# A change to a kernel

A Trainium2 kernel in Tile for eight cores. Each change is traced through the code before it is run; then its result is given, and at the end why.

## The inputs

From the reference program:

~~~python
D_MODEL = 2048
BATCH = 1
SEQ = 256
DEPTH = 2
N_EVEN = (DEPTH + 1) // 2
N_ODD = DEPTH // 2
RMS_EPS = 1e-6
HG_HEADS = 8
HG_KDIM = 128
HG_VDIM = D_MODEL // 2 // HG_HEADS
HG_CHUNK = 64
HG_K_TOTAL = HG_HEADS * HG_KDIM
HG_V_TOTAL = HG_HEADS * HG_VDIM
SB_HEADS = 8
SB_HEAD_DIM = D_MODEL // 2 // SB_HEADS
SB_BLOCK = 128
SB_TOTAL = SB_HEADS * SB_HEAD_DIM
AB_SIZES = (HG_K_TOTAL, HG_K_TOTAL, HG_V_TOTAL, HG_V_TOTAL, SB_TOTAL, SB_TOTAL, SB_TOTAL)
AB_IN_DIM = sum(AB_SIZES)
AB_SPLITS = tuple(int(v) for v in np.cumsum(AB_SIZES)[:-1])
MIX_WIDTH = HG_V_TOTAL + SB_TOTAL
POOL_WINDOWS = (2, 4, 8, 16)
N_POOL_GROUPS = len(POOL_WINDOWS)
POOL_GROUP = D_MODEL // N_POOL_GROUPS
FFN_HIDDEN = -(-8 * D_MODEL // (3 * 256)) * 256
kernel_name = 'hgrn2_stickbreak_pool_hybrid'
_drawn_inputs = setup_float32
def setup_float32(seed: int = 0) -> dict:
    key = jax.random.key(0)
    ks = jax.random.split(key, 14)
    f32 = jnp.float32
    nrm = lambda k, shape, fan_in: jax.random.normal(k, shape, f32) * (fan_in ** -0.5)
    return {
        'x': jax.random.normal(ks[0], (BATCH, SEQ, D_MODEL), f32),
        'mix_norm': 1.0 + 0.02 * jax.random.normal(ks[1], (DEPTH, D_MODEL), f32),
        'ffn_norm': 1.0 + 0.02 * jax.random.normal(ks[2], (DEPTH, D_MODEL), f32),
        'final_norm': 1.0 + 0.02 * jax.random.normal(ks[3], (D_MODEL,), f32),
        'ab_w_in': nrm(ks[4], (N_EVEN, D_MODEL, AB_IN_DIM), D_MODEL),
        'lb_logits': 0.1 * jax.random.normal(ks[5], (N_EVEN + 1, HG_K_TOTAL), f32),
        'hg_out_norm': 1.0 + 0.02 * jax.random.normal(ks[6], (N_EVEN, HG_VDIM), f32),
        'ab_w_out': nrm(ks[7], (N_EVEN, MIX_WIDTH, D_MODEL), MIX_WIDTH),
        'pool_w': nrm(ks[8], (N_ODD, N_POOL_GROUPS, POOL_GROUP, POOL_GROUP), POOL_GROUP),
        'pool_scale': 1.0 + 0.02 * jax.random.normal(ks[9], (N_ODD, D_MODEL), f32),
        'ffn_w_gate': nrm(ks[10], (DEPTH, D_MODEL, FFN_HIDDEN), D_MODEL),
        'ffn_w_up': nrm(ks[11], (DEPTH, D_MODEL, FFN_HIDDEN), D_MODEL),
        'ffn_w_down': nrm(ks[12], (DEPTH, FFN_HIDDEN, D_MODEL), FFN_HIDDEN),
    }
def setup_float32(seed=0):
    import zlib
    import numpy as np
    out = dict(_drawn_inputs(seed))
    spreads = {}
    factors = {'mix_norm': 2.741,
     'ffn_norm': 3.272,
     'final_norm': 2.939,
     'lb_logits': 8.0,
     'hg_out_norm': 6.301,
     'pool_scale': 4.78}
    for name, (base, spread) in spreads.items():
        noise = np.random.default_rng([zlib.crc32(name.encode()), seed]).standard_normal(out[name].shape)
        drawn = base * np.exp(spread * noise) if base else spread * noise
        out[name] = __import__('jax').numpy.asarray(drawn.astype(out[name].dtype))
    for name, factor in factors.items():
        out[name] = (out[name] * factor).astype(out[name].dtype)
    return out
def setup_inputs():
    return {k: jnp.asarray(v).astype(jnp.bfloat16) for k, v in setup_float32(0).items()}
~~~

## The kernel

This version passes the check below. Lines that stand in the diff are not repeated here, as marked.

~~~python
import numpy as np
import ml_dtypes
import concourse.bass as bass
from concourse import mybir
BF = mybir.dt.bfloat16
F32 = mybir.dt.float32
U16 = mybir.dt.uint16
ALU = mybir.AluOpType
ACT = mybir.ActivationFunctionType
AX = mybir.AxisListType
D = 2048
EPS = 1e-6
FMIN = 2.75e-5
ALL8 = ("core_a", "core_b", "hbm")
def input_shard_spec():
    return {
        "ab_w_out": (None, None, ALL8),
        "ffn_norm": (None, ALL8),
        "final_norm": (ALL8,),
        "lb_logits": (None, ALL8),
        "pool_w": (None, ("core_a", "core_b"), None, "hbm"),
# ... lines 22 to 28 stand in the diff
    ident = np.eye(128, dtype=np.float32)
    neg = np.where(i[:, None] >= i[None, :], -1e9, 0.0)
    cb = np.concatenate([ident, neg], axis=1).astype(ml_dtypes.bfloat16)
    upper = -(i[:, None] >= i[None, :]).astype(np.float32)
    cf = np.concatenate([upper, -np.ones((128, 128)), np.ones((128, 128)), ident], axis=1).astype(np.float32)
    mask = (i[:, None] <= i[None, :]).astype(np.uint16)
    band = np.zeros((4, 128, 3, 128), np.float32)
    for g, w in enumerate((2, 4, 8, 16)):
        d = i[None, :] - i[:, None]
        inw = (d >= 0) & (d < w)
        band[g, :, 0] = inw / np.minimum(i + 1, w)[None, :] - ident
        band[g, :, 1] = inw / w - ident
        band[g, :, 2] = (d + 128 < w) / w
    return cb, cf, mask, band
def kernel(tc, ins, outs):
    nc = tc.nc
    out = outs[0]
    cb_np, cf_np, mask_np, band_np = _constants()
    cb_d = nc.inline_tensor(cb_np, name="cb_d")
    cf_d = nc.inline_tensor(cf_np, name="cf_d")
    mask_d = nc.inline_tensor(mask_np, name="mask_d")
# ... lines 50 to 78 stand in the diff
        hmask = cp.tile([128, 128], U16, name="hmask")
# ... lines 80 to 132 stand in the diff
            nc.vector.tensor_scalar(mx, mx, -1.0, None, op0=ALU.mult)
            nc.scalar.activation(e0, pf[:, 20:21], ACT.Exp, bias=mx)
            nc.scalar.activation(e1, pf[:, 21:22], ACT.Exp, bias=mx)
# ... lines 136 to 290 stand in the diff
                for m in range(2):
                    nc.vector.tensor_scalar(pay[:, 128 * m:128 * m + 128], px[:, m, :], pf[:, gcol + m:gcol + m + 1], None, op0=ALU.mult)
                pss = ps([128, 1])
                for m in range(2):
# ... lines 295 to 300 stand in the diff
                return rstd_of(ss[:], name)
            def outproj(h):
                px = ps([128, 2, 128])
                for m in range(2):
                    nc.tensor.matmul(px[:, m, :], xo[:, h, 128 * m:128 * m + 128], ident, start=True, stop=False)
                    for r in range(8):
                        for a in range(2):
# ... lines 308 to 373 stand in the diff
                bs = tp.tile([128, 2, 128], BF, name="bs")
                nc.vector.tensor_scalar(bs[:, 0, :], band[:, h, :], rs4[h][:], None, op0=ALU.mult)
                if h == 1:
                    nc.vector.tensor_scalar(bs[:, 1, :], band[:, 2, :], rs4[0][:], None, op0=ALU.mult)
                pq_ = ps([128, 4, 128])
                for c in range(4):
                    sl = slice(128 * (c % 2), 128 * (c % 2) + 128)
                    nc.tensor.matmul(pq_[:, c, :], xg[h][:, c // 2, sl], bs[:, 0, :], start=True, stop=h == 0)
                    if h == 1:
                        nc.tensor.matmul(pq_[:, c, :], xg[0][:, c // 2, sl], bs[:, 1, :], start=False, stop=True)
                pl = tp.tile([128, 4, 128], BF, name="pl")
                nc.vector.tensor_copy(pl[:, 0:2], pq_[:, 0:2])
                nc.scalar.copy(pl[:, 2:4], pq_[:, 2:4])
                px = ps([128, 2, 128])
                for m in range(2):
                    nc.tensor.matmul(px[:, m, :], x2[h][:, 128 * m:128 * m + 128], ident, start=True, stop=False)
                    for c in range(4):
# ... lines 391 to 417 stand in the diff
~~~

## The check

Each version is built for the chip and then run in the instruction-level simulator with its race detector on. The run must end, and the outputs must be finite and agree with the reference within bounds. A version can fail by a data race, a semaphore race, a deadlock, NaN or inf, wrong values, a read of memory that it has not written, or a refusal by the build. The simulator fills memory that was never written with NaN and refuses most reads of bytes that still belong to an earlier tile. Tile gives a tile its slot at its first write; tiles of one tag take their slots in the order in which the code first writes them, while other ready work may be reordered; a deadlock over slots is found when the kernel is built. The race detector takes semaphore waits and drains, with what follows from them, as order. Queue order serves between TensorE's matmuls and transposes, except in the row-tile case below; on another engine it does not order a compute instruction's write after an earlier compute instruction's read, whatever the distance. It also counts as data races, when nothing orders them, two engines on one PSUM bank and 32-partition quadrant, reads included; two matmuls from different row tiles of one tiling mode into one bank and quadrant; and two Pool instructions in which different Q7 cores both read or both write the same 16 partitions, the cores being counted from each operand's start partition. A wait on an engine's compute instruction covers its earlier compute instructions. Most reads of SBUF or PSUM bytes last written under another tensor's name are refused, padding included.

## Change 1, to the kernel above

~~~diff
--- before.py
+++ after.py
@@ -22,7 +22,8 @@
         "pool_scale": (None, ALL8),
         "ffn_w_gate": (None, None, ALL8),
         "ffn_w_up": (None, None, ALL8),
-        "ffn_w_down": (None, None, ALL8),
+        "ffn_w_down": (None, ALL8, None),
+        "ab_w_in": (None, None, ALL8),
     }
 def _constants():
     i = np.arange(128)
@@ -50,29 +51,41 @@
     band_d = nc.inline_tensor(band_np, name="band_d")
     pid = nc.sync.partition_id()
     pid_v = nc.vector.partition_id()
+    pid_a = nc.scalar.partition_id()
     import contextlib
     with contextlib.ExitStack() as es:
         cp = es.enter_context(tc.sbuf_pool(name="cp", bufs=1))
         tp = es.enter_context(tc.sbuf_pool(name="tp", bufs=2))
         pp = es.enter_context(tc.psum_pool(name="pp", bufs=8))
+        early_stack = es.enter_context(contextlib.ExitStack())
+        ep = early_stack.enter_context(tc.sbuf_pool(name="ep", bufs=1))
+        w = ep.tile([128, 16, 896], BF, name="w")
+        at = early_stack.enter_context(tc.sbuf_pool(name="at", bufs=2))
         def ps(shape, dt=F32):
             return pp.tile(shape, dt, name="ps", tag="ps")
+        inflight = []
+        def wload(out_, in_):
+            d = nc.sync.dma_start(out=out_, in_=in_)
+            if len(inflight) >= 3:
+                tc.add_manual_dep(d.ins, inflight[-3].ins.name,
+                                  mybir.DependencyInfo(mybir.DependencyClass.Sync, mybir.DependencyReason.DATA), reason="pace")
+            inflight.append(d)
         x = ins["x"][0]
         cb = cp.tile([128, 256], BF, name="cb")
         nc.scalar.dma_start(out=cb[:], in_=cb_d[:, :])
         ident, negm = cb[:, 0:128], cb[:, 128:256]
-        prm = cp.tile([32, 128], BF, name="prm")
+        xs = [ep.tile([128, D], BF, name=f"xs{h}", tag=f"xs{h}") for h in range(2)]
+        nc.sync.dma_start(out=xs[0][:], in_=x[0:128, :])
+        prm = ep.tile([32, 128], BF, name="prm")
         nc.scalar.dma_start(out=prm[0:16, :], in_=ins["mix_norm"][0].rearrange("(a b) -> a b", b=128))
         nc.scalar.dma_start(out=prm[16:20, :], in_=ins["ffn_norm"].rearrange("l (a b) -> (l a) b", b=128))
         nc.scalar.dma_start(out=prm[20:22, :], in_=ins["lb_logits"][:, :])
         nc.scalar.dma_start(out=prm[22:23, :], in_=ins["hg_out_norm"][:, :])
-        xs = [cp.tile([128, D], BF, name=f"xs{h}", tag=f"xs{h}") for h in range(2)]
-        for h in range(2):
-            nc.sync.dma_start(out=xs[h][:], in_=x[128 * h:128 * h + 128, :])
-        w = cp.tile([128, 16, 7, 128], BF, name="w", tag="wA")
-        wv = ins["ab_w_in"][0].rearrange("(k p) (s h c) -> p k s h c", p=128, s=7, h=8)
-        for k in range(16):
-            nc.sync.dma_start(out=w[:, k], in_=wv[:, k, :, bass.ds(pid, 1), :].rearrange("p s h c -> p (s h) c"))
+        wv = ins["ab_w_in"][0].rearrange("(k p) n -> p k n", p=128)
+        for k in range(0, 16, 2):
+            nc.sync.dma_start(out=w[:, k:k + 2, :], in_=wv[:, k:k + 2, :])
+            if k == 8:
+                nc.sync.dma_start(out=xs[1][:], in_=x[128:256, :])
         cf = cp.tile([128, 512], F32, name="cf")
         nc.sync.dma_start(out=cf[:], in_=cf_d[:, :])
         upper, nones, ones_f, ident_f = (cf[:, 128 * i:128 * i + 128] for i in range(4))
@@ -80,53 +93,56 @@
         nc.sync.dma_start(out=hmask[:], in_=mask_d[:, :])
         xo = cp.tile([128, 2, 256], BF, name="xo")
         nc.sync.dma_start(out=xo[:], in_=x.rearrange("(h t) d -> t h d", h=2)[:, :, bass.ds(pid * 256, 256)])
-        wo = cp.tile([128, 16, 256], BF, name="wo")
-        nc.sync.dma_start(out=wo[:], in_=ins["ab_w_out"][0].rearrange("(k p) n -> p k n", p=128))
-        def load_gu(l):
-            t = cp.tile([128, 16, 2, 704], BF, name=f"gu{l}", tag="gu")
-            for k in range(0, 16, 2):
+        wo = ep.tile([128, 16, 256], BF, name="wo")
+        for k in range(0, 16, 8):
+            wload(wo[:, k:k + 8], ins["ab_w_out"][0].rearrange("(k p) n -> p k n", p=128)[:, k:k + 8])
+        def load_gu(l, tiles):
+            lo = cp.tile([128, 16, 2, 64], BF, name=f"gul{l}", tag="gul")
+            for c in range(8):
                 for i, n in enumerate(("ffn_w_gate", "ffn_w_up")):
-                    nc.sync.dma_start(out=t[:, k:k + 2, i, :], in_=ins[n][l].rearrange("(k p) n -> p k n", p=128)[:, k:k + 2, :])
-            lo = cp.tile([128, 16, 2, 64], BF, name=f"gul{l}", tag="gul")
-            for k in range(0, 16, 4):
-                nc.vector.tensor_copy(lo[:, k:k + 4], t[:, k:k + 4, :, 640:704])
-            return t, lo
-        def load_wd(l, tag):
-            t = cp.tile([128, 44, 256], BF, name=f"wd{l}", tag=tag)
-            v = ins["ffn_w_down"][l].rearrange("(r q) n -> r q n", r=8)
-            for r in range(8):
-                nc.sync.dma_start(out=t[:, 5 * r:5 * r + 5, :], in_=v[r, 0:640, :].rearrange("(j p) n -> p j n", p=128))
-            vl = ins["ffn_w_down"][l].rearrange("(i two q) n -> two q i n", i=4, two=2)
+                    wload(tiles[c][:, :, i, :], ins[n][l].rearrange("(k p) n -> p k n", p=128)[:, 2 * c:2 * c + 2, :])
+                nc.vector.tensor_copy(lo[:, 2 * c:2 * c + 2], tiles[c][:, :, :, 640:704])
+            return tiles, lo
+        def load_wd(l, t):
+            v = ins["ffn_w_down"][l]
+            for j in range(5):
+                for n in range(1):
+                    wload(t[:, 2048 * j:2048 * j + 2048], v[128 * j:128 * j + 128, :])
             for two in range(2):
-                nc.sync.dma_start(out=t[64 * two:64 * two + 64, 40:44, :], in_=vl[two, 640:704, :, :])
+                wload(t[64 * two:64 * two + 64, 10240:11264], v[640:704, 1024 * two:1024 * two + 1024])
             return t
-        gu0 = load_gu(0)
-        wd0 = load_wd(0, "wA")
-        band = cp.tile([128, 3, 128], F32, name="band")
-        nc.sync.dma_start(out=band[:], in_=band_d[bass.ds(pid // 2, 1), :, :, :].rearrange("o p a b -> p (o a) b"))
-        pw = cp.tile([128, 4, 256], BF, name="pw")
-        nc.sync.dma_start(out=pw[:], in_=ins["pool_w"][0, 0].rearrange("(c p) n -> p c n", p=128))
-        prow = cp.tile([128, 3, 256], BF, name="prow")
-        nc.sync.dma_start(out=prow[:, 0, :], in_=ins["mix_norm"][1:2, bass.ds(pid * 256, 256)].partition_broadcast(128))
-        nc.sync.dma_start(out=prow[:, 1, :], in_=ins["pool_scale"][0:1, :].partition_broadcast(128))
-        nc.sync.dma_start(out=prow[:, 2, :], in_=ins["final_norm"].rearrange("(a b) -> a b", a=1).partition_broadcast(128))
+        gu0 = load_gu(0, [cp.tile([128, 2, 2, 704], BF, name=f"gu0{c}") for c in range(8)])
         G1 = [cp.tile([128, 8, 258], BF, name=f"G1{h}") for h in range(2)]
         G2 = [cp.tile([128, 8, 258], BF, name=f"G2{h}") for h in range(2)]
         G4, G5, G7 = G1, G2, G1
-        GA = [[cp.tile([128, 8, 384], BF, name=f"GA{h}{s}") for s in range(2)] for h in range(2)]
-        shared = [t[:] for t in G1 + G2 + GA[0] + GA[1]]
-        with tc.collective(replica_groups=[list(range(8))], shared_outs=shared, sems=18) as cc:
+        RS = [cp.tile([128, 2048], BF, name=f"RS{h}") for h in range(2)]
+        PR = [cp.tile([128, 8, 128], BF, name=f"PR{h}") for h in range(2)]
+        shared = [t[:] for t in G1 + G2 + RS + PR]
+        with tc.collective(replica_groups=[list(range(8))], shared_outs=shared, sems=16) as cc:
             sems = iter(cc.sems)
             def send(dst, src):
                 s = next(sems)
                 n = cc.remote_dma_broadcast_einops(dst[:].bitcast(F32), src.bitcast(F32), remote_sem=s, repeat="R p f -> S p R f")
                 cc.wait_inc(s, n, acquire=[dst[:]])
+            def scatter(dst, src):
+                s = next(sems)
+                n = cc.remote_dma_broadcast_einops(dst, src, remote_sem=s, rearrange="R p S f -> S p R f")
+                cc.wait_inc(s, n, acquire=[dst])
+            onesb = cp.tile([128, 128], BF, name="onesb")
+            nc.vector.memset(onesb[:], 1.0)
+            stg = [ep.tile([128, 8, 128], BF, name=f"stg{h}") for h in range(2)]
+            atts = [ep.tile([128, 128], BF, name=f"atts{h}") for h in range(2)]
+            pay1 = [ep.tile([128, 258], BF, name=f"pay1{h}") for h in range(2)]
+            for h in range(2):
+                nc.gpsimd.memset(stg[h][:], 0.0)
+                nc.gpsimd.memset(atts[h][:], 0.0)
+                nc.gpsimd.memset(pay1[h][:, 256:258], 0.0)
             pt = ps([128, 32], BF)
             nc.tensor.transpose(pt[:, 0:23], prm[0:23, :], ident[0:23, 0:23])
             pf = cp.tile([128, 32], F32, name="pf")
             nc.vector.tensor_copy(pf[:, 0:23], pt[:, 0:23])
             sc = cp.tile([128, 16], F32, name="sc")
-            mx, e0, e1, sm, lb, bb, aa, nb2, hb, ca, hgn, epsv, mhalf = (sc[:, i:i + 1] for i in range(13))
+            mx, e0, e1, sm, lb, ob, nob, ca, epsv, mhalf = (sc[:, i:i + 1] for i in range(10))
             nc.vector.memset(epsv, EPS)
             nc.vector.memset(mhalf, -0.5)
             nc.vector.tensor_tensor(mx, pf[:, 20:21], pf[:, 21:22], op=ALU.max)
@@ -136,155 +152,172 @@
             nc.vector.tensor_tensor(sm, e0, e1, op=ALU.add)
             nc.vector.reciprocal(sm, sm)
             nc.vector.tensor_tensor(lb, e0, sm, op=ALU.mult)
-            nc.vector.scalar_tensor_tensor(bb, e1, 0.5, sm, op0=ALU.mult, op1=ALU.mult)
-            nc.vector.tensor_tensor(aa, lb, bb, op=ALU.add)
-            nc.vector.tensor_scalar(nb2, bb, -0.5, None, op0=ALU.mult)
-            nc.vector.tensor_scalar(hb, bb, 0.5, None, op0=ALU.mult)
-            nc.vector.tensor_scalar(ca, aa, -1.0, FMIN, op0=ALU.mult, op1=ALU.add)
-            nc.vector.tensor_scalar(hgn, pf[:, 22:23], 0.5, None, op0=ALU.mult)
-            onesb = cp.tile([128, 128], BF, name="onesb")
-            nc.vector.memset(onesb[:], 1.0)
-            khat = [cp.tile([128, 8, 128], BF, name=f"khat{h}") for h in range(2)]
-            for h in range(2):
-                nc.gpsimd.memset(khat[h][:], 0.0)
-            atts = [cp.tile([128, 128], BF, name=f"atts{h}") for h in range(2)]
-            for h in range(2):
-                nc.gpsimd.memset(atts[h][:], 0.0)
+            nc.vector.tensor_tensor(ob, e1, sm, op=ALU.mult)
+            nc.vector.tensor_scalar(nob, ob, -1.0, None, op0=ALU.mult)
+            nc.vector.tensor_scalar(ca, lb, -1.0, FMIN, op0=ALU.mult, op1=ALU.add)
+            hgn = pf[:, 22:23]
             def rstd_of(ssq, name):
-                ms = tp.tile([128, 1], F32, name="ms" + name)
+                ms = tp.tile([128, 1], F32, name="ms" + name, tag="ms")
                 nc.vector.tensor_scalar(ms[:], ssq, 1.0 / D, EPS, op0=ALU.mult, op1=ALU.add)
                 r = cp.tile([128, 1], F32, name="rstd" + name)
                 nc.gpsimd.tensor_tensor(r[:], ms[:], mhalf, op=ALU.pow)
                 return r
-            hT = cp.tile([128, 16, 256], BF, name="hT", tag="hT")
-            for h in range(2):
+            hT = [ep.tile([128, 16, 128], BF, name=f"hT{h}") for h in range(2)]
+            def norm_x(h):
                 sq = tp.tile([128, 2], F32, name="sqx")
-                junk = cp.tile([128, 1024], BF, name="junk")
-                junk2 = cp.tile([128, 1024], BF, name="junk2")
+                junk = ep.tile([128, 1024], BF, name="junk", tag="khat0")
+                junk2 = ep.tile([128, 1024], BF, name="junk2", tag="khat1")
                 nc.scalar.activation(junk[:], xs[h][:, 0:1024], ACT.Square, accum_out=sq[:, 0:1])
                 nc.vector.scalar_tensor_tensor(junk2[:], xs[h][:, 1024:2048], 1.0, xs[h][:, 1024:2048], op0=ALU.mult, op1=ALU.mult, accum_out=sq[:, 1:2])
                 ss = tp.tile([128, 1], F32, name="ssx")
                 nc.vector.tensor_tensor(ss[:], sq[:, 0:1], sq[:, 1:2], op=ALU.add)
                 r = rstd_of(ss[:], f"x{h}")
-                nc.vector.tensor_scalar(xs[h][:], xs[h][:], r[:], None, op0=ALU.mult)
+                nc.vector.tensor_scalar(xs[h][:, 0:1024], xs[h][:, 0:1024], r[:], None, op0=ALU.mult)
+                nc.scalar.activation(xs[h][:, 1024:2048], xs[h][:, 1024:2048], ACT.Copy, scale=r[:])
                 for c0 in range(0, 16, 8):
                     pt = ps([128, 8, 128], BF)
                     for c in range(8):
                         nc.tensor.transpose(pt[:, c, :], xs[h][:, 128 * (c0 + c):128 * (c0 + c) + 128], ident)
                     for c in range(8):
-                        dst = hT[:, c0 + c, 128 * h:128 * h + 128]
+                        dst = hT[h][:, c0 + c, :]
                         if c % 2:
                             nc.scalar.activation(dst, pt[:, c, :], ACT.Copy, scale=pf[:, c0 + c:c0 + c + 1])
                         else:
                             nc.vector.tensor_scalar(dst, pt[:, c, :], pf[:, c0 + c:c0 + c + 1], None, op0=ALU.mult)
-            pq, pfa, pg, pqb, pkb, piv0, piv1 = (ps([128, 256]) for _ in range(7))
-            for k in range(16):
-                st, sp_ = k == 0, k == 15
-                for t, s in ((pfa, 1), (pq, 0), (pg, 3), (pqb, 4), (pkb, 5)):
-                    nc.tensor.matmul(t[:], w[:, k, s, :], hT[:, k, :], start=st, stop=sp_)
-                for h, t in enumerate((piv0, piv1)):
-                    nc.tensor.matmul(t[:], hT[:, k, 128 * h:128 * h + 128], w[:, k, 2:7:4, :], start=st, stop=sp_)
-            thf = cp.tile([128, 256], F32, name="thf")
-            nc.scalar.activation(thf[:], pfa[:], ACT.Tanh, scale=0.5)
-            tq = cp.tile([128, 256], F32, name="tq")
-            nc.scalar.activation(tq[:], pq[:], ACT.Tanh, scale=0.5)
-            tg = cp.tile([128, 256], F32, name="tg")
-            nc.scalar.activation(tg[:], pg[:], ACT.Tanh, scale=0.5)
-            tb = cp.tile([128, 256], F32, name="tb")
-            nc.vector.tensor_scalar(tb[:], thf[:], bb, ca, op0=ALU.mult, op1=ALU.max)
-            lf = cp.tile([128, 256], F32, name="lf")
-            nc.scalar.activation(lf[:], tb[:], ACT.Ln, bias=aa)
-            kk = cp.tile([128, 256], F32, name="kk")
-            nc.vector.tensor_scalar(kk[:], thf[:], nb2, hb, op0=ALU.mult, op1=ALU.add)
-            qs = cp.tile([128, 256], F32, name="qs")
-            nc.vector.scalar_tensor_tensor(qs[:], tq[:], 1.0, pq[:], op0=ALU.add, op1=ALU.mult)
-            gs = cp.tile([128, 256], F32, name="gs")
-            nc.vector.scalar_tensor_tensor(gs[:], tg[:], 1.0, pg[:], op0=ALU.add, op1=ALU.mult)
-            nc.vector.tensor_scalar(gs[:], gs[:], hgn, None, op0=ALU.mult)
-            qb = cp.tile([128, 256], BF, name="qb")
-            nc.scalar.mul(qb[:], pqb[:], 128.0 ** -0.5)
-            kb = cp.tile([128, 256], BF, name="kb")
-            nc.vector.tensor_copy(kb[:], pkb[:])
-            iv = [cp.tile([128, 256], BF, name=f"iv{h}") for h in range(2)]
-            nc.scalar.copy(iv[0][:], piv0[:])
-            nc.vector.tensor_copy(iv[1][:], piv1[:])
-            pay1 = [cp.tile([128, 258], BF, name=f"pay1{h}") for h in range(2)]
-            for h in range(2):
-                nc.gpsimd.memset(pay1[h][:, 256:258], 0.0)
-            gc = [cp.tile([128, 128], F32, name=f"gc{h}") for h in range(2)]
-            ekk = cp.tile([128, 2, 8, 128], F32, name="ekk", tag="hT")
-            def hgrn(h):
-                ek = ekk[:, h]
-                t0 = 128 * h
+            slot_v = [nc.vector.snap((pid_v * 7 + j) % 8) for j in range(7)]
+            slot_a = [nc.scalar.snap((pid_a * 7 + j) % 8) for j in range(7)]
+            def evac(h, j, p):
+                if j % 2:
+                    nc.scalar.copy(stg[h][:, bass.ds(slot_a[j], 1), :], p[:].unsqueeze(1))
+                else:
+                    nc.vector.tensor_copy(stg[h][:, bass.ds(slot_v[j], 1), :], p[:].unsqueeze(1))
+            def proj(h):
+                if h == 0:
+                    pj = [ps([128, 128]) for j in range(7)]
+                    for k in range(16):
+                        for j in range(7):
+                            nc.tensor.matmul(pj[j][:], w[:, k, 128 * j:128 * j + 128], hT[h][:, k, :], start=k == 0, stop=k == 15)
+                    for j in range(7):
+                        evac(h, j, pj[j])
+                else:
+                    for j in range(7):
+                        p = ps([128, 128])
+                        for k in range(16):
+                            nc.tensor.matmul(p[:], w[:, k, 128 * j:128 * j + 128], hT[h][:, k, :], start=k == 0, stop=k == 15)
+                        evac(h, j, p)
+                scatter(PR[h][:], stg[h][:])
+            rslot_v = [nc.vector.snap((pid_v + 8 * s) // 7) for s in range(7)]
+            kkg = [ep.tile([128, 128], F32, name=f"kk{h}") for h in range(2)]
+            gc = [ep.tile([128, 128], F32, name=f"gc{h}") for h in range(2)]
+            iv = [ep.tile([128, 2, 128], BF, name=f"iv{h}") for h in range(2)]
+            kbs = [ep.tile([128, 128], BF, name=f"kbs{h}") for h in range(2)]
+            def section(h, s):
+                return PR[h][:, bass.ds(rslot_v[s], 1), :]
+            def unpack(h):
+                qk = at.tile([128, 128], BF, name="qk")
+                nc.vector.tensor_scalar(qk[:].unsqueeze(1), section(h, 4), 128.0 ** -0.5, None, op0=ALU.mult)
+                nc.vector.tensor_copy(kbs[h][:].unsqueeze(1), section(h, 5))
+                x3 = at.tile([128, 3, 128], BF, name="x3")
+                for i, s in enumerate((1, 0, 3)):
+                    nc.vector.tensor_scalar(x3[:, i:i + 1, :], section(h, s), -80.0, None, op0=ALU.max)
+                vt = at.tile([128, 2, 128], BF, name="vt")
+                nc.vector.tensor_copy(vt[:, 0:1, :], section(h, 2))
+                nc.vector.tensor_copy(vt[:, 1:2, :], section(h, 6))
+                pv = ps([128, 2, 128], BF)
+                for i in range(2):
+                    nc.tensor.transpose(pv[:, i, :], vt[:, i, :], ident)
+                nc.vector.tensor_copy(iv[h][:], pv[:])
+                return qk, x3
+            def hgrn(h, x3):
+                sg = at.tile([128, 3, 128], F32, name="sg3")
+                nc.scalar.activation(sg[:], x3[:], ACT.Exp, scale=-1.0)
+                nc.vector.tensor_scalar(sg[:], sg[:], 1.0, None, op0=ALU.add)
+                nc.vector.reciprocal(sg[:], sg[:])
+                tb = at.tile([128, 128], F32, name="tb")
+                nc.vector.tensor_scalar(tb[:], sg[:, 0, :], ob, ca, op0=ALU.mult, op1=ALU.max)
+                lf = at.tile([128, 128], F32, name="lf")
+                nc.scalar.activation(lf[:], tb[:], ACT.Ln, bias=lb)
                 g = gc[h]
-                nc.vector.tensor_tensor_scan(g[:], onesb[:], lf[:, t0:t0 + 128], 0.0, op0=ALU.mult, op1=ALU.add)
-                gm = tp.tile([128, 8, 16], F32, name="gm")
+                nc.vector.tensor_tensor_scan(g[:], onesb[:], lf[:], 0.0, op0=ALU.mult, op1=ALU.add)
+                gm = at.tile([128, 8, 16], F32, name="gm")
                 g3 = g[:].rearrange("p (b s) -> p b s", s=16)
                 nc.vector.tensor_tensor(gm[:], g3, g3[:, :, 7:8].to_broadcast([128, 8, 16]), op=ALU.subtract)
-                eq = tp.tile([128, 128], F32, name="eq")
+                kk = kkg[h]
+                nc.vector.tensor_scalar(kk[:], sg[:, 0, :], nob, ob, op0=ALU.mult, op1=ALU.add)
+                qs = at.tile([128, 128], F32, name="qs")
+                nc.vector.tensor_tensor(qs[:], sg[:, 1, :], x3[:, 1, :], op=ALU.mult)
+                eq = at.tile([128, 128], F32, name="eq")
                 nc.scalar.activation(eq[:], gm[:].rearrange("p b s -> p (b s)"), ACT.Exp)
-                qh = tp.tile([128, 128], BF, name="qh")
-                nc.vector.tensor_tensor(qh[:], eq[:], qs[:, t0:t0 + 128], op=ALU.mult)
+                qh = at.tile([128, 128], BF, name="qh")
+                nc.vector.tensor_tensor(qh[:], eq[:], qs[:], op=ALU.mult)
+                ek = ep.tile([128, 8, 128], F32, name=f"ek{h}", tag=f"xs{h}")
+                khat = ep.tile([128, 8, 128], BF, name=f"khat{h}", tag=f"khat{h}")
+                nc.gpsimd.memset(khat[:], 0.0)
                 pa = ps([128, 128])
                 for i in range(8):
                     n = 16 * (i + 1)
                     nc.scalar.activation(ek[:, i, 0:n], g[:, 0:n], ACT.Exp, scale=-1.0, bias=g[:, 16 * i + 7:16 * i + 8])
-                    nc.vector.tensor_tensor(khat[h][:, i, 0:n], ek[:, i, 0:n], kk[:, t0:t0 + n], op=ALU.mult)
-                    nc.tensor.matmul(pa[:, 16 * i:16 * i + 16], khat[h][:, i, :], qh[:, 16 * i:16 * i + 16], start=True, stop=True)
+                    nc.vector.tensor_tensor(khat[:, i, 0:n], ek[:, i, 0:n], kk[:, 0:n], op=ALU.mult)
+                    nc.tensor.matmul(pa[:, 16 * i:16 * i + 16], khat[:, i, :], qh[:, 16 * i:16 * i + 16], start=True, stop=True)
                 nc.vector.copy_predicated(atts[h][:], hmask[:], pa[:])
+                gs = at.tile([128, 128], F32, name="gs")
+                nc.vector.scalar_tensor_tensor(gs[:], x3[:, 2, :], hgn, sg[:, 2, :], op0=ALU.mult, op1=ALU.mult)
                 po = ps([128, 128])
-                nc.tensor.matmul(po[:], iv[h][:, 0:128], atts[h][:], start=True, stop=h == 0)
                 if h == 1:
-                    ea = tp.tile([128, 128], F32, name="ea")
+                    ea = at.tile([128, 128], F32, name="ea")
                     nc.scalar.activation(ea[:], gc[0][:], ACT.Exp, scale=-1.0, bias=gc[0][:, 127:128])
-                    ka = tp.tile([128, 128], BF, name="ka")
-                    nc.vector.tensor_tensor(ka[:], ea[:], kk[:, 0:128], op=ALU.mult)
-                    eb = tp.tile([128, 128], F32, name="eb")
+                    ka = at.tile([128, 128], BF, name="ka")
+                    nc.vector.tensor_tensor(ka[:], ea[:], kkg[0][:], op=ALU.mult)
+                    eb = at.tile([128, 128], F32, name="eb")
                     nc.scalar.activation(eb[:], g[:], ACT.Exp)
-                    qi = tp.tile([128, 128], BF, name="qi")
-                    nc.vector.tensor_tensor(qi[:], eb[:], qs[:, 128:256], op=ALU.mult)
+                    qi = at.tile([128, 128], BF, name="qi")
+                    nc.vector.tensor_tensor(qi[:], eb[:], qs[:], op=ALU.mult)
                     pb = ps([128, 128])
                     nc.tensor.matmul(pb[:], ka[:], qi[:], start=True, stop=True)
-                    ab = tp.tile([128, 128], BF, name="ab")
+                    ab = at.tile([128, 128], BF, name="ab")
                     nc.scalar.copy(ab[:], pb[:])
-                    nc.tensor.matmul(po[:], iv[0][:, 0:128], ab[:], start=False, stop=True)
-                sq = tp.tile([128, 128], BF, name="sqo")
+                    nc.tensor.matmul(po[:], iv[0][:, 0, :], ab[:], start=True, stop=False)
+                nc.tensor.matmul(po[:], iv[h][:, 0, :], atts[h][:], start=h == 0, stop=True)
+                sq = at.tile([128, 128], BF, name="sqo")
                 nc.scalar.activation(sq[:], po[:], ACT.Square)
                 pss = ps([128, 128])
                 nc.tensor.matmul(pss[:], onesb[:], sq[:], start=True, stop=True)
-                lr = tp.tile([128, 128], F32, name="lr")
+                lr = at.tile([128, 128], F32, name="lr")
                 nc.scalar.activation(lr[:], pss[:], ACT.Ln, scale=1.0 / 128, bias=epsv)
                 nc.scalar.activation(lr[:], lr[:], ACT.Exp, scale=-0.5)
-                og = tp.tile([128, 128], F32, name="og")
-                nc.vector.tensor_tensor(og[:], po[:], gs[:, t0:t0 + 128], op=ALU.mult)
+                og = at.tile([128, 128], F32, name="og")
+                nc.vector.tensor_tensor(og[:], po[:], gs[:], op=ALU.mult)
                 nc.vector.tensor_tensor(pay1[h][:, 0:128], og[:], lr[:], op=ALU.mult)
-            def stick(h):
+            def stick(h, q):
                 n = h + 1
                 pz = ps([128, 2, 128])
-                q = qb[:, 128 * h:128 * h + 128]
                 for b in range(n):
-                    nc.tensor.matmul(pz[:, b, :], kb[:, 128 * b:128 * b + 128], q, start=b == 0, stop=False)
+                    nc.tensor.matmul(pz[:, b, :], kbs[b][:], q[:], start=b == 0, stop=False)
                     if b == h:
                         nc.tensor.matmul(pz[:, b, :], ident, negm, start=False, stop=True)
-                za = tp.tile([128, 2, 128], F32, name="za")
+                za = at.tile([128, 2, 128], F32, name="za")
                 nc.scalar.activation(za[:, 0:n], pz[:, 0:n], ACT.Abs)
                 nc.scalar.activation(za[:, 0:n], za[:, 0:n], ACT.Exp, scale=-1.0)
                 nc.scalar.activation(za[:, 0:n], za[:, 0:n], ACT.Ln, bias=1.0)
-                spl = tp.tile([128, 2, 128], F32, name="spl")
+                spl = at.tile([128, 2, 128], F32, name="spl")
                 nc.vector.scalar_tensor_tensor(spl[:, 0:n], pz[:, 0:n], 0.0, za[:, 0:n], op0=ALU.max, op1=ALU.add)
                 for b in range(n):
                     nc.tensor.matmul(pz[:, b, :], upper, spl[:, b, :], start=False, stop=b == h, skip_group_check=True)
                     if b < h:
                         nc.tensor.matmul(pz[:, b, :], nones, spl[:, 1, :], start=False, stop=True, skip_group_check=True)
-                wt = tp.tile([128, 2, 128], BF, name="wt")
+                wt = at.tile([128, 2, 128], BF, name="wt")
                 nc.scalar.activation(wt[:, 0:n], pz[:, 0:n], ACT.Exp)
                 po = ps([128, 128])
                 for b in range(n):
-                    nc.tensor.matmul(po[:], iv[b][:, 128:256], wt[:, b, :], start=b == 0, stop=b == h)
+                    nc.tensor.matmul(po[:], iv[b][:, 1, :], wt[:, b, :], start=b == 0, stop=b == h)
                 nc.vector.tensor_copy(pay1[h][:, 128:256], po[:])
+            def attention(h):
+                qk, x3 = unpack(h)
+                hgrn(h, x3)
+                stick(h, qk)
+                send(G1[h], pay1[h][:])
             x1T = [cp.tile([128, 2, 128], BF, name=f"x1T{h}") for h in range(2)]
             def dmajor_tail(px, xT, gcol, G):
-                nc.scalar.copy(xT[:], px[:])
                 pay = tp.tile([128, 258], BF, name="pay")
                 sq = tp.tile([128, 2, 128], BF, name="sqd")
                 nc.scalar.activation(sq[:], px[:], ACT.Square)
@@ -295,6 +328,7 @@
                     nc.tensor.matmul(pss[:], sq[:, m, :], onesb[:, 0:1], start=m == 0, stop=m == 1)
                 nc.vector.tensor_copy(pay[:, 256:258].bitcast(F32), pss[:])
                 send(G, pay[:])
+                nc.scalar.copy(xT[:], px[:])
             def gathered_rstd(G, name):
                 ss = tp.tile([128, 1], F32, name="ssg")
                 nc.vector.tensor_reduce(ss[:], G[:].bitcast(F32)[:, :, 128:129].rearrange("p r o -> p (r o)"), axis=AX.X, op=ALU.add)
@@ -308,66 +342,89 @@
                             nc.tensor.matmul(px[:, m, :], wo[:, 8 * a + r, 128 * m:128 * m + 128], G1[h][:, r, 128 * a:128 * a + 128],
                                              start=False, stop=(r == 7 and a == 1))
                 dmajor_tail(px, x1T[h], 16, G2[h])
-            def ffn_up(l, h, G, gul):
+            def ffn(l, h, G, gul, wd, xT):
                 gu, lo = gul
                 rs = gathered_rstd(G, f"f{l}{h}")
                 dg = tp.tile([128, 128], F32, name="dg")
                 nc.vector.tensor_scalar(dg[:], ident_f, rs[:], None, op0=ALU.mult)
                 pr = ps([128, 128])
                 nc.tensor.matmul(pr[:], ones_f, dg[:], start=True, stop=True)
-                R = cp.tile([128, 1, 128], F32, name=f"R{l}{h}")
+                R = cp.tile([128, 1, 128], F32, name=f"R{l}{h}", tag=f"R{h}")
                 nc.vector.tensor_copy(R[:, 0, :], pr[:])
-                for s in range(2):
-                    act = tp.tile([128, 3, 128], BF, name="act")
-                    for jj in range(3):
-                        j = 3 * s + jj
-                        pg_ = ps([128, 2, 128])
-                        t = tp.tile([128, 2, 128], BF, name="gut")
-                        sg = tp.tile([128, 128], BF, name="sg")
-                        if j < 5:
-                            for i in range(2):
-                                for k in range(16):
-                                    nc.tensor.matmul(pg_[:, i, :], gu[:, k, i, 128 * j:128 * j + 128], G[:, k // 2, 128 * (k % 2):128 * (k % 2) + 128],
-                                                     start=k == 0, stop=k == 15)
-                            nc.vector.tensor_tensor(t[:], pg_[:], R[:].to_broadcast([128, 2, 128]), op=ALU.mult)
-                            nc.scalar.activation(sg[:], t[:, 0, :], ACT.Silu)
-                            nc.vector.tensor_tensor(act[:, jj, :], sg[:], t[:, 1, :], op=ALU.mult)
-                        else:
+                act = tp.tile([128, 6, 128], BF, name="act")
+                for j in (5, 0, 1, 2, 3, 4):
+                    pg_ = ps([128, 2, 128])
+                    t = tp.tile([128, 2, 128], BF, name="gut")
+                    sg = tp.tile([128, 128], BF, name="sg")
+                    if j < 5:
+                        for i in range(2):
                             for k in range(16):
-                                nc.tensor.matmul(pg_[:, 0, :], lo[:, k].rearrange("p a b -> p (a b)"), G[:, k // 2, 128 * (k % 2):128 * (k % 2) + 128],
+                                nc.tensor.matmul(pg_[:, i, :], gu[k // 2][:, k % 2, i, 128 * j:128 * j + 128], G[:, k // 2, 128 * (k % 2):128 * (k % 2) + 128],
                                                  start=k == 0, stop=k == 15)
-                            nc.vector.tensor_tensor(t[:, 0, :], pg_[:, 0, :], R[:, 0, :], op=ALU.mult)
-                            nc.scalar.activation(sg[64:128, :], t[0:64, 0, :], ACT.Silu)
-                            nc.vector.tensor_tensor(act[64:128, jj, :], sg[64:128, :], t[64:128, 0, :], op=ALU.mult)
-                            nc.vector.tensor_tensor(act[0:64, jj, :], sg[64:128, :], t[64:128, 0, :], op=ALU.mult)
-                    send(GA[h][s], act[:].rearrange("p a b -> p (a b)"))
-            def ffn_down(h, xT, wd):
-                nc.vector.tensor_copy(GA[h][1][64:128, 0:8:2, 256:384], GA[h][1][64:128, 1:8:2, 256:384])
-                pd = ps([128, 256])
-                first = True
-                for s in range(2):
-                    for r in range(8):
-                        for jj in range(3 - s):
-                            nc.tensor.matmul(pd[:], GA[h][s][:, r, 128 * jj:128 * jj + 128], wd[:, 5 * r + 3 * s + jj, :], start=first, stop=False)
-                            first = False
+                        nc.vector.tensor_tensor(t[:], pg_[:], R[:].to_broadcast([128, 2, 128]), op=ALU.mult)
+                        nc.scalar.activation(sg[:], t[:, 0, :], ACT.Silu)
+                        nc.vector.tensor_tensor(act[:, j, :], sg[:], t[:, 1, :], op=ALU.mult)
+                    else:
+                        for k in range(16):
+                            nc.tensor.matmul(pg_[:, 0, :], lo[:, k].rearrange("p a b -> p (a b)"), G[:, k // 2, 128 * (k % 2):128 * (k % 2) + 128],
+                                             start=k == 0, stop=k == 15)
+                        nc.vector.tensor_tensor(t[:, 0, :], pg_[:, 0, :], R[:, 0, :], op=ALU.mult)
+                        nc.scalar.activation(sg[64:128, :], t[0:64, 0, :], ACT.Silu)
+                        nc.vector.tensor_tensor(act[64:128, j, :], sg[64:128, :], t[64:128, 0, :], op=ALU.mult)
+                        nc.vector.tensor_tensor(act[0:64, j, :], sg[64:128, :], t[64:128, 0, :], op=ALU.mult)
+                st = tp.tile([128, 2048], BF, name="st")
+                pd = [ps([128, 512]) for n in range(4)]
+                for n in (0, 2, 1, 3):
+                    lo_p = 64 * (n // 2)
+                    nc.tensor.matmul(pd[n][:], act[lo_p:lo_p + 64, 5, :], wd[lo_p:lo_p + 64, 10240 + 512 * (n % 2):10752 + 512 * (n % 2)], start=True, stop=False)
+                for n in range(4):
+                    for j in range(5):
+                        nc.tensor.matmul(pd[n][:], act[:, j, :], wd[:, 2048 * j + 512 * n:2048 * j + 512 * n + 512], start=False, stop=j == 4)
+                    if n % 2:
+                        nc.scalar.copy(st[:, 512 * n:512 * n + 512], pd[n][:])
+                    else:
+                        nc.vector.tensor_copy(st[:, 512 * n:512 * n + 512], pd[n][:])
+                rv = RS[h][:].rearrange("p (r f) -> p r f", r=8)
+                scatter(rv, st[:].rearrange("p (r f) -> p r f", r=8))
+                s4 = tp.tile([128, 4, 256], BF, name="s4")
+                nc.vector.tensor_tensor(s4[:], rv[:, 0:4], rv[:, 4:8], op=ALU.add)
+                px = ps([128, 256])
                 for m in range(2):
-                    nc.tensor.matmul(pd[:, 128 * m:128 * m + 128], xT[:, m, :], ident, start=False, stop=False)
-                for i in range(4):
-                    nc.tensor.matmul(pd[:], GA[h][1][:, 2 * i, 256:384], wd[:, 40 + i, :], start=False, stop=i == 3)
-                return pd
+                    nc.tensor.matmul(px[:, 128 * m:128 * m + 128], xT[:, m, :], ident, start=m == 0, stop=False)
+                for r in range(4):
+                    nc.tensor.matmul(px[:], ident, s4[:, r, :], start=False, stop=r == 3)
+                return px
             def tmajor_tail(pd, grow, G, keep):
                 pay = tp.tile([128, 258], BF, name="payt")
                 j2 = tp.tile([128, 256], BF, name="j2")
                 nc.scalar.activation(j2[:], pd[:], ACT.Square, accum_out=pay[:, 256:258].bitcast(F32))
+                nc.vector.tensor_tensor(pay[:, 0:256], pd[:], grow, op=ALU.mult)
+                send(G, pay[:])
                 if keep is not None:
                     nc.scalar.copy(keep[:], pd[:])
-                nc.vector.tensor_tensor(pay[:, 0:256], pd[:], grow, op=ALU.mult)
-                send(G, pay[:])
+            for h in range(2):
+                norm_x(h)
+                proj(h)
+                attention(h)
+            for h in range(2):
+                outproj(h)
+            early_stack.close()
+            lp = es.enter_context(tc.sbuf_pool(name="lp", bufs=1, reuse_waits="tile"))
+            wd0 = load_wd(0, lp.tile([128, 11264], BF, name="wd0"))
+            band = cp.tile([128, 3, 128], F32, name="band")
+            nc.sync.dma_start(out=band[:], in_=band_d[bass.ds(pid // 2, 1), :, :, :].rearrange("o p a b -> p (o a) b"))
+            pw = cp.tile([128, 4, 256], BF, name="pw")
+            nc.sync.dma_start(out=pw[:], in_=ins["pool_w"][0, 0].rearrange("(c p) n -> p c n", p=128))
+            prow = cp.tile([128, 3, 256], BF, name="prow")
+            nc.sync.dma_start(out=prow[:, 0, :], in_=ins["mix_norm"][1:2, bass.ds(pid * 256, 256)].partition_broadcast(128))
+            nc.sync.dma_start(out=prow[:, 1, :], in_=ins["pool_scale"][0:1, :].partition_broadcast(128))
+            nc.sync.dma_start(out=prow[:, 2, :], in_=ins["final_norm"].rearrange("(a b) -> a b", a=1).partition_broadcast(128))
+            nc.vector.tensor_tensor(pw[:], pw[:], prow[:, 1:2, :].to_broadcast([128, 4, 256]), op=ALU.mult)
+            gu1 = load_gu(1, [lp.tile([128, 2, 2, 704], BF, name=f"gu1{c}") for c in range(8)])
             x2 = [cp.tile([128, 256], BF, name=f"x2{h}") for h in range(2)]
             x3T = [cp.tile([128, 2, 128], BF, name=f"x3T{h}") for h in range(2)]
             xg = [cp.tile([128, 2, 256], BF, name=f"xg{h}") for h in range(2)]
             rs4 = [None, None]
-            nc.gpsimd.tensor_tensor(pw[:], pw[:], prow[:, 1:2, :].to_broadcast([128, 4, 256]), op=ALU.mult)
             def poolmix(h):
                 rs4[h] = gathered_rstd(G4[h], f"p{h}")
                 nc.vector.tensor_copy(xg[h][:], G4[h][:, bass.ds((pid_v // 2) * 2, 2), 0:256])
@@ -391,27 +448,16 @@
                         nc.tensor.matmul(px[:, m, :], pw[:, c, 128 * m:128 * m + 128], pl[:, c, :], start=False, stop=c == 3)
                 dmajor_tail(px, x3T[h], 18, G5[h])
             for h in range(2):
-                stick(h)
-                hgrn(h)
-                send(G1[h], pay1[h][:])
+                px = ffn(0, h, G2[h], gu0, wd0, x1T[h])
+                tmajor_tail(px, prow[:, 0, :], G4[h], x2[h])
+                poolmix(h)
+            wd1 = None
             for h in range(2):
-                outproj(h)
-            for h in range(2):
-                ffn_up(0, h, G2[h], gu0)
-            for h in range(2):
-                pd = ffn_down(h, x1T[h], wd0)
-                tmajor_tail(pd, prow[:, 0, :], G4[h], x2[h])
-            gu1 = load_gu(1)
-            wd1 = load_wd(1, "wA")
-            for h in range(2):
-                poolmix(h)
-            for h in range(2):
-                ffn_up(1, h, G5[h], gu1)
-            for h in range(2):
-                pd = ffn_down(h, x3T[h], wd1)
-                tmajor_tail(pd, prow[:, 2, :], G7[h], None)
-            for h in range(2):
+                if wd1 is None:
+                    wd1 = load_wd(1, cp.tile([128, 11264], BF, name="wd1"))
+                px = ffn(1, h, G5[h], gu1, wd1, x3T[h])
+                tmajor_tail(px, prow[:, 2, :], G7[h], None)
                 rs = gathered_rstd(G7[h], f"o{h}")
-                ot = cp.tile([128, 8, 256], BF, name=f"ot{h}", tag=f"xs{h}")
+                ot = tp.tile([128, 8, 256], BF, name="ot", tag="st")
                 nc.vector.tensor_scalar(ot[:], G7[h][:, :, 0:256], rs[:], None, op0=ALU.mult)
                 nc.sync.dma_start(out=out[0, 128 * h:128 * h + 128, :], in_=ot[:].rearrange("p a b -> p (a b)"))
~~~

### Trace

1. The hunks, in order.
 - Shard spec: `ffn_w_down` is split on its rows, `ab_w_in` on its columns.
 - Setup: pools `ep` (bufs 1) and `at` (bufs 2) on `early_stack`; `w` is [128,16,896]; `wload` adds a pacing dependency; `xs` and `prm` move to `ep`.
 - Loads: `wo` goes to `ep`, gate and up weights become eight tiles, `wd` is [128,11264]; the `band`, `pw` and `prow` loads move later.
 - Collective: `RS` and `PR` replace `GA`; `sems=16`; `scatter` is new.
 - Front end: `norm_x`, `proj`, `evac`, `unpack`, `hgrn`, `stick`.
 - FFN: `ffn` sums partial products through `scatter`.
 - Tail: `early_stack.close()`, pool `lp` with `reuse_waits="tile"`, new main loops, `ot` on tag `st`.

2. Is the count of 16 semaphores enough? `proj` scatters twice, `attention` sends G1 twice, `outproj` sends G2 twice. Layer 0 `ffn` scatters twice and sends G4 twice; `poolmix` sends G5 twice; layer 1 scatters twice and sends G7 twice. That is 2+2+2+2+2+2+2+2 = 16, which `sems=16` covers exactly.

3. Are the shards consistent? `ab_w_in` has 7*1024 = 7168 columns, so 896 per core, matching `w`. Global block b = 7*pid + j; block b is section b//8, head b%8. `slot_v[j] = (pid*7+j)%8` is the head, hence the destination core. For seven consecutive j the slots are distinct, and one slot stays zero from the memset. The receiver, head c, needs section s: block 8s + c, held by core (8s+c)//7, which is `rslot_v[s] = (pid_v + 8*s)//7`. For c=7, s=6 it is 55//7 = 7, in range. Block 8s+c on core r goes to slot (8s+c)%8 = c. Correct. The section order q, f, i, g, qb, kb, v follows the old indices 0, 1, 2, 3, 4, 5, 6.

4. `scatter` uses `rearrange="R p S f -> S p R f"` on [128,8,128] bf16, without the F32 bitcast that `send` uses. Source slot S goes to core S, destination slot R is the sender. Is any dtype rule broken? The printed lines show none, and the Trainium skill does not say.

5. Can one core's scatter or send overwrite a buffer still read elsewhere? G1 is filled in `attention`, read in `outproj`, then rewritten as G4 by `tmajor_tail` of layer 0. A peer can send G4[0] only after its `RS[0]` wait, which needs every core's `st`; a core's `st` for h follows its `ffn` on G2[h], which needs all cores' G2[h], which follows all cores' `outproj(h)` reads of G1[h]. Closed by data dependence. G2 becomes G5: G5[h] is sent after G4[h] from every core, after each one's `RS[h]` and hence its last up matmul on G2[h]. `gathered_rstd` on G2 feeds the same act, so it also precedes. G1 again becomes G7: G7[h] follows layer 1 RS[h], which follows every core's G5[h] send, which follows its `poolmix(h)` reads of G4[h].

6. `xg[h]` keeps what `poolmix(1)` needs from h=0, so G4[0] is not read later. The `rs4[0]` reduction of G4[0] precedes its `bs`, which precedes the G5[0] send. RS[h] reuse: layer 1 scatter into RS[h] needs a peer's G5[h] complete, which needs this core's G5[h] send, after `s4` read RS[h]. The read and the send are joined by data. These hold on every core.

7. Is PSUM safe? Pool `pp` has 8 bufs under one tag, one bank each. In `proj(0)` seven `pj` banks live together. `norm_x(0)` uses two `pt`, earlier ones. In `ffn`: `pr`, `pg_`, then four `pd`, `px`. First writes: the code writes `pd` in order 0, 2, 1, 3 while `ps` is called 0..3. Slots are granted at first write, all four fit, so no cycle.

8. Row tiles: `pd[n]` gets a K=64 matmul from partitions `lo_p` 0 or 64, then K=128 matmuls. n = 0 and 1 use rows 0-63, n = 2 and 3 rows 64-127; each `pd[n]` is its own bank, so within one `ffn` call two half-row tiles do not share a bank. The full-row matmuls that follow use a different tiling mode, and the stated race covers row tiles of one mode. The bank-level question is closed by the separate tiles. Do the 64-row operands match? `wd` rows two*64 hold v[640:704, 1024*two ...], so pd[0], pd[1] take columns 0-1023 from rows 0-63, and pd[2], pd[3] take 1024-2047 from rows 64-127 at offset 512*(n%2). The `act` block 5 holds the same 64 hidden rows in both halves, by the two VectorE writes. Correct.

9. Those writes: `act[0:64, j]` reads `sg[64:128]` and `t[64:128]`, both starting at quadrant 2. `sg[64:128]` is written by ACT from `t[0:64]`. `lo` is gate columns then up columns, so rows 0-63 gate, 64-127 up. Correct.

10. `px` in `ffn`: first matmul `start=m == 0` clears the bank's bits; m=1 writes clear columns 128-255 and overwrites. Then `ident @ s4[r]` adds over all 256. Does `xT[:, m].T @ ident` give token-major? lhsT = xT [d, t], so out is [t, d]. Good. `s4` as rhs is [t, 256]. The sum over eight cores is paired first in bf16, small rounding.

11. `hgrn` h=1: `po` begins with the `iv[0]`, `ab` matmul start=True, stop=False, then `iv[1]` with start False. For h=0, start True. Right. Before: tb = bb*tanh, aa+; now ob*sigmoid max ca, then Ln bias lb; ca = FMIN - lb. lb + ob*sig equals the earlier value. kk = ob(1-sig). `qs` is sigmoid times x; before (tanh+1)*x was twice that, but the earlier `kk` used bb = ob/2 with hb = bb/2... (1 - tanh)*bb/2 = ob(1-sig)/2, so the half is balanced. `gs` with full `hgn`. Consistent.

12. x3 is clamped at -80, so exp(80)=5.5e34 is finite and its reciprocal is positive. `atts` and `khat` are zeroed. `khat` on tag `khat0` shares the slot with `junk` and `ek` with `xs`; ek[128,8,128] F32 is 4096 bytes and xs is 4096. `junk` is 2048, khat 2048.

13. Can those tags deadlock or interleave badly? First writes per tag: `khat0`: junk (h=0), khat0 (h=0 attention), junk (h=1). `norm_x(1)` writes its `junk` after `khat0` is released by the pa matmuls; no circular need. `khat1`: junk2, junk2, khat1. `xs0`: xs then ek0 after proj's transposes. `R{h}` with bufs 1: released after layer 0's act.

14. `ek[:, i, 0:n]` is read only over 0:n. `za`, `spl`, `wt` are read over 0:n. `x3` and `vt` are fully written; `pz` writes cover n blocks. In `stick(1)` b=0 gets start True, b=1 start False on cleared bits: overwrite. Fine.

15. Legality: `pv` bf16 transposes write unit-step even runs and VectorE reads it. `gs` has PSUM-free inputs. `qh` and `og` read at most one PSUM input. `memset` of `stg` on Pool covers the whole tile and `evac` writes are dynamic slices, all Tile-tracked. `tensor_tensor(px...)` with `grow` is one PSUM, one SBUF. `ones_f` F32 matmul is unchanged. `pay` slot tags are unchanged in `tp`.

16. Space, per partition in bytes. cp: cb 512, cf 2048, hmask 256, xo 1024, gu0 8*5632=45056, gul 4096, G1+G2 4*4128=16512, RS 8192, PR 4096, onesb 256, pf 128, sc 64, x1T 1024, R 1024, band 1536, pw 2048, prow 1536, x2 1024, x3T 1024, xg 2048, wd1 22528, small tiles besides: roughly 115500. tp (x2): st 4096, act 1536, s4 2048, pl 1024, bs, gut, sqd, sg, dg, j2, pay, payt about 4000, so about 25500. lp: 22528+45056=67584. The sum is about 208600 against about 212992, with tags padded. ep+at: w 28672, xs 8192, wo 8192, hT 8192, stg 4096, khat 4096, the rest about 5400, `at` about 24000: near 90000.

17. That early sum is larger: 115500+25500+90000 = 231000, over 212992, if pools reserved everything at once. Tiles of `cp` such as `wd1` (22528), `band`, `pw`, `prow` first appear after `early_stack.close()`, though pools that size a region as a whole would count them. Recount `at` (bufs 2): qk 256, x3 768, vt 512, sg3 1536, tb, lf, gm, qs, eq, gs, lr, og, ea, eb 10*512=5120, qh, ka, qi, ab, sqo 5*256=1280, za 1024, spl 1024, wt 512: 12032, doubled 24064. ep: w 28672, xs 8192, prm 256, wo 8192, stg 4096, atts 512, pay1 1032, junk/khat 4096, hT 8192, kk 1024, gc 1024, iv 1024, kbs 512: 66824. Together 90888. Whether later `cp` tiles may sit in the closed region is decided by the builder, and the author's placing of `wd1` in `cp` after the close, with `lp` given `reuse_waits`, fits such a reuse; without `wd1`, `band`, `pw`, `prow`, x2, x3T, xg the early total is about 200700.

18. Pacing: `wload` depends on the load three back on the same queue, issued earlier in order. Layer 1's `gul` slot (bufs 1) waits for layer 0's `lo` readers, yet `load_gu(1)` stands before layer 0's `ffn` in the code. The copies to `gul1` on VectorE wait for layer 0's matmuls of j=5 for h=1, which come from later code. Is that a cycle? VectorE work of layer 0 is needed for them; release of `gul0` depends on accessors, and `ffn(0)` is traced after `gul1` is allocated. Tags are written in code order, and `gul0`'s readers are later instructions that are ready to be reordered ahead, since Tile's scheduler is a heap of ready work and the release waits for all accessors. So the copy waits unscheduled, and no cycle follows.

19. Weighing: the exchange order, indices and arithmetic close. The riskiest access is the reuse of early bytes by `lp`, closed by Tile's waits for the users of those bytes; the space total of step 17 is the open point. The forecast is a pass, with a build refusal for space as the main alternative.

Verdict before the run: it passes the check (chance of passing: 66 in 100).

### Result

The version was refused by the build.

~~~text
ValueError: Not enough space for pool "at" with 23.5 kb per partition, max_allocated=0 in MemoryType.SB. There was 4.03125 kb per partition left
Pool allocated at kernel.py:71
~~~

## Trying a fix

Step 17 left this total open. The message settles it: pool "at" asks for 23.5 kb (12032 bytes, doubled, as counted there) and finds 4.03125 kb, 19.46875 kb short. The whole of `cp` is reserved from the start, so the 22528 bytes (22 kb) of `wd1` count although it is first written after `early_stack.close()`. The line that puts `wd1` in `cp` must move it to the late pool `lp`.

~~~diff
--- before.py
+++ after.py
@@ -455,5 +455,5 @@
             for h in range(2):
                 if wd1 is None:
-                    wd1 = load_wd(1, cp.tile([128, 11264], BF, name="wd1"))
+                    wd1 = load_wd(1, lp.tile([128, 11264], BF, name="wd1"))
                 px = ffn(1, h, G5[h], gu1, wd1, x3T[h])
                 tmajor_tail(px, prow[:, 2, :], G7[h], None)
~~~

Without `wd1` in `cp`, 26.03 kb stand before `at`, which takes 23.5. After the close, `ep` gives back about 65.3 kb, so about 91.3 kb are free for `lp`, now 22+44+22 = 88 kb. The margin of about 3.3 kb is small. `wd1` keeps its own slot, and Tile orders its writes after the early tiles under its bytes; `reuse_waits="tile"` only limits the wait to those. The main risk is a fault that this refusal hid: slot order on `gul`, or a race in the new exchanges. Chance of passing: 66 in 100.

The patched version passed the check.

The run confirms the placement: `at` fits once `wd1` is out of `cp`, and `lp` holds all three weight sets. The forecast's fears about `gul` and the exchanges did not come true in the check; the patched version was not run on a chip. The patch cures the fault for the check and gives up only the freedom of `wd1` from early tiles under its bytes. The cause's "must move it to the late pool `lp`" is too strong: a second pool opened after the close would serve too.

## Why change 1 failed

The deciding rule, which the message and the repair bear out, is that a pool takes space for every tag it ever holds, for as long as it is open. `cp` is entered on the outer stack, so its late tiles count beside `ep` and `at`. Before the change, layer 1's down weights had no space of their own: `load_wd(1, "wA")` reused the slot that `w` and `wd0` had held.

On a chip. The build refuses this version, so no program exists and nothing reaches a chip.

The trace in hindsight. Step 17 went wrong. It reached "115500+25500+90000 = 231000, over 212992", then set the excess aside because "the author's placing of `wd1` in `cp` after the close" fitted a reuse. That assumed `cp` could grow into the closed region, resting on the author's intent. The printed code shows `cp` entered on the outer stack before `early_stack`, with `lp` alone given `reuse_waits="tile"`; the total over the limit was the finding. That sum overflows by about 18000 bytes and the message's figures give 19936, so the rough count was good enough to decide. Its 24064 bytes for `at` are exact.

Step 16's 208600 adds `cp`, `tp` and `lp` for the late phase, which fits; the early phase was the one that did not. Its `lp` of 67584 is right for the failing version and becomes 90112 in the patched version. Step 18's cycle question was closed by reordering, and the patched version also traces `load_gu(1)` before layer 0's `ffn`, without a deadlock. Step 13 names the wrong function: `proj` has no transposes, and those that read `xs` stand in `norm_x`; its conclusion that `ek` follows them on the tag is not changed by that. Step 10 has the transposed identity product right, and step 2's count of 16 stands.

To carry over. When a long-lived pool gains a large tile under a new tag, add it to that pool's size for the whole life of the pool, and sum it with every pool open at the same time, even if the tile is first written after those have closed.
